# A change to a kernel

A Trainium2 kernel in Tile. Each change is traced through the code before it is run; then its result is given, and at the end why.

## The inputs

From the reference program:

~~~python
D_MODEL = 1024
BATCH = 1
SEQ = 256
DEPTH = 1
N_META = 16
CHUNK = 128
META_PAD = (-N_META) % CHUNK
RET_HEADS = 8
RET_DK = 64
RET_DV = 128
RET_QK_W = RET_HEADS * RET_DK
RET_V_W = RET_HEADS * RET_DV
MLA_HEADS = 8
MLA_Q_RANK = 384
MLA_KV_RANK = 256
MLA_NOPE = 64
MLA_ROPE = 32
MLA_DV = 64
MLA_QK = MLA_NOPE + MLA_ROPE
D_FF = ((-(-8 * D_MODEL // 3) + 255) // 256) * 256
ROPE_BASE = 10000.0
RMS_EPS = 1e-6
GN_EPS = 1e-5
SPLIT_SIZES = (RET_QK_W, RET_QK_W, RET_V_W, RET_V_W, MLA_Q_RANK, MLA_KV_RANK, MLA_ROPE, D_MODEL, D_MODEL)
SPLIT_IDX = tuple(int(s) for s in np.cumsum(SPLIT_SIZES)[:-1])
D_IN = int(sum(SPLIT_SIZES))
DEPTH_2 = 2
N_EVEN = (DEPTH_2 + 1) // 2
N_ODD = DEPTH_2 // 2
MIX_W = D_MODEL
A_WIDTH = MIX_W // 2
A_GROUPS = 8
A_GDIM = A_WIDTH // A_GROUPS
B_WIDTH = MIX_W // 2
B_HEADS = 8
B_HDIM = B_WIDTH // B_HEADS
QBLOCK = 128
C_HEADS = 4
C_V = MIX_W // C_HEADS
C_QK = C_V // 2
C_CHUNK = 128
CONV_W = 4
D_FF_2 = 4 * D_MODEL
EPS = 1e-6
def setup_inputs(seed=0):
    out = dict(first_inputs(seed))
    for name, value in second_inputs(seed + 1).items():
        if name != "x":
            out[name + "_2"] = value
    return out
def setup_inputs(seed=0):
    import zlib
    import numpy as np
    out = dict(_drawn_inputs(seed))
    spreads = {}
    factors = {'norm_mix_w': 2.985,
     'ret_gn_w': 6.405,
     'mla_q_norm_w': 8.0,
     'mla_kv_norm_w': 8.0,
     'norm_ffn_w': 3.245,
     'sg_ln_g_2': 3.972,
     'sg_ln_b_2': 8.0,
     'sb_q_norm_g_2': 5.48,
     'sb_k_norm_g_2': 5.459,
     'od_conv_b_2': 8.0,
     'od_i_b_2': 64.0,
     'od_out_norm_g_2': 3.643}
    for name, (base, spread) in spreads.items():
        noise = np.random.default_rng([zlib.crc32(name.encode()), seed]).standard_normal(out[name].shape)
        drawn = base * np.exp(spread * noise) if base else spread * noise
        out[name] = jnp.asarray(drawn.astype(out[name].dtype))
    for name, factor in factors.items():
        out[name] = (out[name] * factor).astype(out[name].dtype)
    return out
~~~

## The kernel

This version passes the check below. Parts that the changes do not touch are left out, as marked.

~~~python
import numpy as np
from contextlib import ExitStack
import concourse.bass as bass
import concourse.tile as tile
from concourse import mybir
F32 = mybir.dt.float32
F32R = mybir.dt.float32r
I32 = mybir.dt.int32
AF = mybir.ActivationFunctionType
ALU = mybir.AluOpType
AX = mybir.AxisListType
PSUM = bass.MemoryType.PSUM
D = 1024
T = 256
NM = 16
NA = T + NM
KT = [(0, 96), (96, 96), (192, 80)]
D_FF = 2816
BLK = 1024
SHIFT = 28
_S = np.cumsum([0, 512, 512, 1024, 1024, 384, 256, 32, 1024, 1024])
RQ, RK, RV, RG, CQ, CKV, KR, GRET, GMLA = [int(v) for v in _S[:-1]]
W_NAMES = ["w_in", "w_ret_out", "w_uq", "w_uk", "w_uv", "w_mla_out", "w_o", "w_ffn_gate", "w_ffn_up",
           "w_ffn_down", "ev_w_in_2", "ev_w_out_2", "mlp_w1_2", "mlp_w2_2", "od_w_in_2", "od_w_out_2"]
def _fm(name, layer, k0, nk, cols, group=2):
    out = []
    for g in range(0, len(cols), group):
        for kt in range(nk):
            for c in cols[g:g + group]:
                out.append((name, layer, k0 + kt * 128, c))
    return out
def _nat(name, layer, nk, c0, n):
    out = []
    for c in range(c0, c0 + n, 512):
        for kt in range(nk):
            out.append((name, layer, kt * 128, np.arange(c, c + 512)))
    return out
def _cols(c0, n):
    return [np.arange(c, c + 128) for c in range(c0, c0 + n, 128)]
def _uq_cols():
    nope = [np.concatenate([np.arange(h * 96, h * 96 + 64) for h in (2 * f, 2 * f + 1)]) for f in range(4)]
    rope = [np.concatenate([np.arange(h * 96 + 64, h * 96 + 96) for h in range(4 * f, 4 * f + 4)]) for f in range(2)]
    return nope + rope
def stream_plan():
    p = []
    p += _fm("w_in", 0, 0, 8, _cols(CKV, 256))
    p += [("w_in", 0, kt * 128, np.arange(KR, KR + 32)) for kt in range(8)]
    p += _fm("w_in", 0, 0, 8, _cols(CQ, 384), 3)
    p += _fm("w_in", 0, 0, 8, _cols(RK, 512), 1)
    p += _fm("w_in", 0, 0, 8, _cols(RQ, 512))
    p += _fm("w_in", 0, 0, 8, _cols(RV, 1024), 1)
    p += _fm("w_uk", 0, 0, 2, _cols(0, 512), 1)
    p += _nat("w_uv", 0, 2, 0, 512)
    p += _fm("w_uq", 0, 0, 3, _uq_cols())
    p += _nat("w_in", 0, 8, RG, 1024)
    p += _fm("w_in", 0, 0, 8, _cols(GRET, 1024))
    p += _fm("w_in", 0, 0, 8, _cols(GMLA, 1024))
    for g in range(4):
        p += _fm("w_ret_out", 0, 0, 8, _cols(g * 256, 256))
        p += _fm("w_mla_out", 0, 0, 4, _cols(g * 256, 256))
    p += _fm("w_o", 0, 0, 8, _cols(0, 1024))
    for f in range(22):
        for kt in range(8):
            for w in ("w_ffn_gate", "w_ffn_up"):
                p.append((w, 0, kt * 128, np.arange(f * 128, f * 128 + 128)))
    p += _fm("w_ffn_down", 0, 0, 22, _cols(0, 1024))
    p += _fm("ev_w_in_2", 0, 0, 8, _cols(1024, 512))
    p += _nat("ev_w_in_2", 0, 8, 512, 512)
    p += _fm("ev_w_in_2", 0, 0, 8, _cols(1536, 512))
    p += _fm("ev_w_in_2", 0, 0, 8, _cols(0, 512))
    p += _nat("ev_w_in_2", 0, 8, 2048, 512)
    p += _fm("ev_w_out_2", 0, 0, 4, _cols(0, 1024), 8)
    p += _fm("ev_w_out_2", 0, 512, 4, _cols(0, 1024))
    p += _fm("mlp_w1_2", 0, 0, 8, _cols(0, 4096))
    p += _fm("mlp_w2_2", 0, 0, 32, _cols(0, 1024))
    gates = np.full(64, -1)
    gates[0:4] = 3072 + np.arange(4)
    gates[32:36] = 3076 + np.arange(4)
    for h in range(4):
        p += _fm("od_w_in_2", 0, 0, 8, _cols(h * 128, 128) + _cols(512 + h * 128, 128))
        if h == 0:
            p += [("od_w_in_2", 0, kt * 128, gates) for kt in range(8)]
    p += _nat("od_w_in_2", 0, 8, 1024, 1024)
    p += _fm("od_w_in_2", 0, 0, 8, _cols(2048, 1024))
    p += _fm("od_w_out_2", 0, 0, 6, _cols(0, 1024), 8)
    p += _fm("od_w_out_2", 0, 768, 2, _cols(0, 1024))
    p += _fm("mlp_w1_2", 1, 0, 8, _cols(0, 4096))
    p += _fm("mlp_w2_2", 1, 0, 32, _cols(0, 768))
    p += _fm("mlp_w2_2", 1, 0, 32, _cols(768, 256), 1)
    return p
def place(plan):
    pos, offs = 0, []
    for _, _, _, cols in plan:
        w = len(cols)
        if pos // BLK != (pos + w - 1) // BLK:
            pos = (pos // BLK + 1) * BLK
        offs.append(pos)
        pos += w
    return offs, -(-pos // BLK)
PLAN = stream_plan()
OFFS, NBLK = place(PLAN)
def pack_weights(inp):
    out = np.zeros((128, NBLK * BLK), np.float32)
    for (name, layer, k0, cols), o in zip(PLAN, OFFS):
        w = inp[name][layer]
        if cols[0] >= 0 and cols[-1] - cols[0] == len(cols) - 1:
            out[:, o:o + len(cols)] = w[k0:k0 + 128, cols[0]:cols[-1] + 1]
        else:
            ok = np.nonzero(cols >= 0)[0]
            out[:, o + ok] = w[k0:k0 + 128, cols[ok]]
    return np.ascontiguousarray(out.reshape(128, NBLK, BLK).transpose(1, 0, 2))
VEC = [("g1", 8), ("gn", 8), ("qn", 3), ("kvn", 2), ("g2", 8), ("gf", 8), ("gm0", 8), ("gp0", 8), ("gm1", 8),
       ("gp1", 8), ("qg", 1), ("kg", 1), ("cw", 32), ("cb", 8), ("ib", 1), ("fb", 1), ("og", 8), ("df", 8), ("db", 8)]
# ... lines 114 to 117 left out
NVEC = _o
def _ft(v):
    return v.reshape(-1, 128).T
def pack_vec(i):
    rep = lambda v: np.broadcast_to(v[None], (128, v.shape[0]))
    d = {"g1": _ft(i["norm_mix_w"][0]), "gn": _ft(i["ret_gn_w"][0]), "qn": _ft(i["mla_q_norm_w"][0]),
         "kvn": _ft(i["mla_kv_norm_w"][0]), "g2": _ft(i["norm_ffn_w"][0]), "gf": _ft(i["norm_final_w"]),
         "gm0": _ft(i["mix_norm_g_2"][0]), "gp0": _ft(i["mlp_norm_g_2"][0]), "gm1": _ft(i["mix_norm_g_2"][1]),
         "gp1": _ft(i["mlp_norm_g_2"][1]), "qg": np.tile(i["sb_q_norm_g_2"][0], 2)[:, None],
         "kg": np.tile(i["sb_k_norm_g_2"][0], 2)[:, None],
         "cw": i["od_conv_w_2"][0].reshape(4, 8, 128).transpose(2, 1, 0).reshape(128, 32),
         "cb": _ft(i["od_conv_b_2"][0]), "ib": np.repeat(i["od_i_b_2"][0], 32)[:, None],
         "fb": np.repeat(i["od_f_b_2"][0], 32)[:, None], "og": _ft(i["od_out_norm_g_2"][0]),
         "df": rep(i["ret_decay_fwd"][0]), "db": rep(i["ret_decay_bwd"][0])}
    return np.ascontiguousarray(np.concatenate([d[n] for n, _ in VEC], 1))
def pack_even(i):
    w = i["sg_w_2"][0].transpose(2, 0, 1).reshape(128, 1024)
    b = np.repeat(i["sg_b_2"][0].reshape(4, 2, 1, 128), 64, 2).reshape(4, 128, 128).transpose(1, 0, 2).reshape(128, 512)
    g = np.broadcast_to(i["sg_ln_g_2"][0][None], (128, 512))
    c = np.broadcast_to(i["sg_ln_b_2"][0][None], (128, 512))
    return np.ascontiguousarray(np.concatenate([w, b, g, c], 1))
def constants():
    a = np.arange(128)
    k, m = a[:, None], a[None, :]
    eye = (k == m)
    rotm = np.zeros((128, 128))
# ... lines 144 to 147 left out
    tri01 = (k <= m)
    h4 = np.arange(4)[None, :]
    sel4 = (k == 32 * h4)
    spi = (k == h4)
# ... lines 152 to 162 left out
NCST = _o
def tables():
    pos = np.arange(NA, dtype=np.float32)
    def t(dim):
        half = dim // 2
        inv = (10000.0 ** (-np.arange(half) / half)).astype(np.float32)
        ang = (pos[:, None] * inv[None, :].astype(np.float32)).astype(np.float32)
        f = np.arange(128) % half
        return np.cos(ang).T[f], np.sin(ang).T[f]
# ... lines 172 to 176 left out
    rel = (q - 176 - p).astype(np.float32)
    return np.concatenate([cr, sr, cm, sm, np.maximum(rel, 0), np.maximum(-rel, 0)], 1).astype(np.float32)
class K:
    def __init__(s, ctx, tc, ap):
        s.tc, s.nc, s.ap = tc, tc.nc, ap
        E = ctx.enter_context
        s.p_const = E(tc.tile_pool(name="const", bufs=1))
        s.p_raw = E(tc.tile_pool(name="raw", bufs=5))
        s.p_hl = E(tc.tile_pool(name="hl", bufs=4))
        s.p_slot = E(tc.tile_pool(name="slot", bufs=1))
        s.p_wk = E(tc.tile_pool(name="wk", bufs=1))
        s.p_sm = E(tc.tile_pool(name="sm", bufs=4))
        s.ps_st = E(tc.tile_pool(name="psst", bufs=4, space=PSUM))
        s.ps_sd = E(tc.tile_pool(name="pssd", bufs=4, space=PSUM))
        s.cst = s.p_const.tile([128, 864], F32, name="cst")[:, :NCST]
        s.vec = s.p_const.tile([128, 192], F32, name="vec")[:, :NVEC]
        s.x = s.p_const.tile([128, 8, NA], F32, name="x")
        uv = lambda t: t[:, 12:12 + 2560].rearrange("p (k n) -> p k n", k=8)[:, :, :NA]
        s.uH = uv(s.p_const.tile([128, 2688], F32R, name="uH"))
        s.uL = uv(s.p_const.tile([128, 2688], F32R, name="uL"))
        s.si = 0
        s.blk = -1
        s.loaded = 0
        s.raws = []
        s.steps = []
        s.every = s.acc = 0.0
    def side(s, steps, every):
        s.steps += steps
        s.every = every
    def tick(s, n=1.0):
        s.acc += n
        while s.steps and s.acc >= s.every:
            s.acc -= s.every
            s.steps.pop(0)()
        if not s.steps:
            s.acc = 0.0
    def drain(s):
        while s.steps:
            s.steps.pop(0)()
    def c(s, n, a=0, b=None):
        o, w = COFF[n]
        return s.cst[:, o + a:o + (w if b is None else b)]
    def v(s, n, i=0, k=1):
        o, _ = VOFF[n]
        return s.vec[:, o + i:o + i + k]
    WK = {"e512": (512, 4), "w512": (544, 4), "w256": (272, 4), "ss": (512, 2), "sq": (544, 2), "rb": (256, 2), "rrb": (256, 1), "P": (288, 4), "cva": (256, 1), "cvb": (256, 1)}
    def wk(s, w=512, tag="w512"):
        z, bufs = s.WK[tag]
        return s.p_wk.tile([128, z], F32, tag=tag, name=tag, bufs=bufs)[:, :w]
    def slot(s, i, shape, dt=F32, off=None):
        if off is None:
            off = SHIFT if dt == F32R else 0
        n = 1
        for d in shape[1:]:
            n *= d
        t = s.p_slot.tile([shape[0], -(-(n + off) // 64) * 64], dt, tag=f"s{i}", name=f"s{i}")[:, off:off + n]
        names = "abcd"[:len(shape) - 1]
        if len(names) == 1:
            return t
        return t.rearrange(f"p ({' '.join(names)}) -> p {' '.join(names)}", **dict(zip(names, shape[1:])))
    def sm(s, w, tag="sm"):
        return s.p_sm.tile([128, w], F32, tag=tag, name=tag, bufs=2 if w >= 8 else 4)
    def pst(s):
        return s.ps_st.tile([128, 512], F32, tag="st", name="st")
    def psd(s):
        return s.ps_sd.tile([128, 512], F32, tag="sd", name="sd")
    def mm(s, out, l, r, start, stop):
        s.nc.tensor.matmul(out, lhsT=l, rhs=r, start=start, stop=stop, skip_group_check=True)
    def transpose(s, out, a, n=128):
        s.nc.tensor.transpose(out, a, s.c("eye", 0, n)[:n])
    def take(s, name, width):
        n, _, _, cols = PLAN[s.si]
        assert n == name and len(cols) == width, (n, name, len(cols), width)
        o = OFFS[s.si]
        s.si += 1
        nc = s.nc
        if o // BLK != s.blk:
            s.blk = o // BLK
            if s.blk >= s.loaded:
                s.load()
            raw = s.raws.pop(0)
            s.H = s.p_hl.tile([128, BLK], F32R, tag="H", name="H")
            s.L = s.p_hl.tile([128, BLK], F32R, tag="L", name="L")
            n = 512 if s.blk < 2 else BLK
            for c in range(0, BLK, n):
                s.h_copy = nc.scalar.copy(s.H[:, c:c + n], raw[:, c:c + n])
                nc.vector.tensor_sub(s.L[:, c:c + n], raw[:, c:c + n], s.H[:, c:c + n].bitcast(F32))
        q = o % BLK
        return s.H[:, q:q + width], s.L[:, q:q + width]
    def load(s, n=BLK):
        raw = s.p_raw.tile([128, BLK], F32, tag="raw", name="raw")
        for c in range(0, BLK, n):
            s.nc.sync.dma_start(out=raw[:, c:c + n], in_=s.ap["wpack"][s.loaded][:, c:c + n])
        s.raws.append(raw)
        s.loaded += 1
    def mm3(s, out, wh, wl, xh, xl, first, last):
        s.mm(out, wh, xh, first, False)
        s.mm(out, wh, xl, False, False)
        s.mm(out, wl, xh, False, last)
    def fm(s, names, nk, outs, H, L, width=128, starts=None, k0=0, last=True):
        for kt in range(k0, nk):
            for i, (n, o) in enumerate(zip(names, outs)):
                wh, wl = s.take(n, width)
                s.mm3(o, wh, wl, H(kt), L(kt), kt == 0 and (starts is None or starts[i]), last and kt == nk - 1)
                s.tick(width / 128.0)
    def fm2(s, name, nk, H, L, name2=None):
        p = s.pst().rearrange("p (f n) -> p f n", f=2)
        s.fm((name, name2 or name), nk, (p[:, 0], p[:, 1]), H, L, starts=(True, False))
        return p
    def nat(s, name, nk, H, L, rows, width=512):
        ps = [s.pst() for _ in rows]
        for kt in range(nk):
            wh, wl = s.take(name, width)
            for p, (t0, n) in zip(ps, rows):
                h, l = H(kt)[:, t0:t0 + n], L(kt)[:, t0:t0 + n]
                s.mm(p[:n], h, wh, kt == 0, False)
                s.mm(p[:n], l, wh, False, False)
                s.mm(p[:n], h, wl, False, kt == nk - 1)
            s.tick(2.0 * len(rows))
        return ps
    def split(s, hi, lo, src):
        s.nc.scalar.copy(hi, src)
        s.nc.vector.tensor_sub(lo, src, hi.bitcast(F32))
    def split_scaled(s, hi, lo, src, g):
        s.nc.scalar.activation(hi, src, AF.Copy, scale=g)
        s.nc.vector.scalar_tensor_tensor(lo, src, g, hi.bitcast(F32), ALU.mult, ALU.subtract)
    def rpow(s, out, ms, scale, eps, n):
        nc = s.nc
        t = s.sm(16, "rp")[:out.shape[0], :n]
        nc.vector.tensor_scalar(t, ms, scale, eps, ALU.mult, ALU.add)
        nc.gpsimd.tensor_tensor(out, t, s.c("mhalf", 0, n)[:out.shape[0]], ALU.pow)
    def u_tile(s, kt, g, m=NM):
        s.split_scaled(s.uH[:, kt, m:], s.uL[:, kt, m:], s.x[:, kt, m:], g)
    def stats(s, ss, k2, src=None):
        nc = s.nc
        xs = s.x[:, k2:k2 + 2, NM:] if src is None else src
        v = lambda t: t.rearrange("p (a n) -> p a n", a=2)[:, :, :T]
        if k2 == 0:
            nc.gpsimd.tensor_mul(ss, xs, xs)
        elif k2 < 6:
            q = v(s.wk(2 * NA, "sq"))
            nc.gpsimd.tensor_mul(q, xs, xs)
            nc.gpsimd.tensor_add(ss, ss, q)
            if k2 == 4:
                nc.gpsimd.tensor_add(ss[:, 0], ss[:, 0], ss[:, 1])
        else:
            q = v(s.wk(2 * NA, "sq"))
            nc.vector.tensor_mul(q, xs, xs)
            nc.vector.tensor_add(q[:, 0], q[:, 0], q[:, 1])
            nc.vector.tensor_add(ss[:, 0], ss[:, 0], q[:, 0])
    def colsum(s, parts, tiles):
        p = s.psd()
        for j, (t0, n) in enumerate(tiles):
            for a, z in enumerate(parts):
                s.mm(p[:n, j:j + 1], z[:, t0:t0 + n], s.c("one"), a == 0, a == len(parts) - 1)
        return p
    def bcast(s, out, cols, tiles, m=128):
        p = s.psd()
        for j, (t0, n) in enumerate(tiles):
            s.mm(p[:m, t0:t0 + n], cols[:n, j:j + 1].to_broadcast([n, m]), s.c("eye", 0, n)[:n], True, True)
        nt = tiles[-1][0] + tiles[-1][1]
        if out is None:
            return p[:m, :nt]
        s.nc.scalar.copy(out, p[:m, :nt])
    TT = [(0, 128), (128, 128)]
    def new_ss(s):
        return s.wk(2 * T, "ss").rearrange("p (a n) -> p a n", a=2)
    def rstd(s):
        r = s.sm(2, "rstd")
        rb = s.wk(T, "rb")
        ss = s.ss
        def a():
            p = s.colsum([ss[:, 0]], s.TT)
            s.rpow(r, p[:, 0:2], 1.0 / D, 1e-6, 2)
        s.side([a, lambda: s.bcast(rb, r, s.TT)], 4)
        return r, rb
    def U(s, m=NM):
        return (lambda kt: s.uH[:, kt, m:]), (lambda kt: s.uL[:, kt, m:])
    def b2(s, rb):
        n = rb.shape[1]
        return rb.rearrange("p (o n) -> p o n", o=1).to_broadcast([128, 2, n])
    def mixer1(s):
        nc, ap = s.nc, s.ap
        dma = nc.sync.dma_start
        one = s.sm(1, "warm")
        wz = s.wk(256, "w256")
        nc.vector.memset(wz, 0.0)
        pz = s.psd()
        wz = wz.bitcast(F32R)
        for i in range(WARM):
            s.mm(pz[:, 0:256], wz[:, 0:128], wz, True, True)
        nc.gpsimd.memset(one, 1.0)
        nc.scalar.activation(one, one, AF.Exp)
        tabs = s.slot(17, [128, 4 * NA])
        rel = s.slot(18, [128, 896])
        dma(out=s.x[:, 0:2], in_=ap["xT"][:, 0:2])
        dma(out=s.vec, in_=ap["vec"])
        s.load(512)
        dma(out=s.x[:, 2:4], in_=ap["xT"][:, 2:4])
        dma(out=s.x[:, 4:6], in_=ap["xT"][:, 4:6])
        s.load(512)
        dma(out=s.x[:, 6:8], in_=ap["xT"][:, 6:8])
        s.load()
        dma(out=s.cst, in_=ap["cst"])
        dma(out=tabs, in_=ap["tabs"][:, :4 * NA])
        s.load()
        dma(out=rel, in_=ap["tabs"][:, 4 * NA:])
        s.load()
        tab = [tabs[:, i * NA:(i + 1) * NA] for i in range(4)]
        relp, relm = rel[:, :448], rel[:, 448:]
        H, L = s.U(0)
        Ht, Lt = s.U()
        for kt in range(8):
            s.u_tile(kt, s.v("g1", kt), 0)
        ckvH = s.slot(0, [128, 2, NA], F32R)
        ckvL = s.slot(1, [128, 2, NA], F32R)
        ps = [s.pst()[:, :NA], s.pst()[:, :NA]]
        s.fm(("w_in",) * 2, 8, ps, H, L)
        sq = s.slot(5, [128, 2, NA])
        for f in range(2):
            s.split_scaled(ckvH[:, f], ckvL[:, f], ps[f], s.v("kvn", f))
            nc.scalar.activation(sq[:, f], ps[f], AF.Square)
        nc.gpsimd.tensor_add(sq[:, 0], sq[:, 0], sq[:, 1])
        pkr = s.pst()[:32, :NA]
        s.fm(("w_in",), 8, (pkr,), H, L, 32)
        sg, sv = s.slot(2, [128, 4, NA]), s.slot(7, [128, 2, NA])
        for k2 in (0, 2):
            nc.gpsimd.tensor_mul(sg[:, k2:k2 + 2], s.x[:, k2:k2 + 2], s.x[:, k2:k2 + 2])
        nc.gpsimd.tensor_add(sg[:, 0:2], sg[:, 0:2], sg[:, 2:4])
        with s.tc.issue_after(s.h_copy.ins):
            for q, k2 in ((sv, 4), (sg[:, 2:4], 6)):
                nc.scalar.activation(q, s.x[:, k2:k2 + 2], AF.Square)
        for q in (sg[:, 0:2], sg[:, 2:4]):
            nc.vector.tensor_add(sv, sv, q)
        nc.vector.tensor_add(sv[:, 0], sv[:, 0], sv[:, 1])
        akr = s.wk()[:32, :NA]
        nc.scalar.copy(akr, pkr)
        r96 = s.p_const.tile([128, 3], F32, name="r96")
        r128 = s.p_const.tile([128, 2], F32, name="r128")
        rb = s.p_const.tile([128, NA], F32, name="rb1")
        cosr = s.p_const.tile([128, NA], F32, name="cosr")
        sinr = s.p_const.tile([128, NA], F32, name="sinr")
        Km = [s.slot(3, [96, 4, NA]), s.slot(4, [96, 4, NA])]
        rk96 = s.p_const.tile([128, 3], F32, name="rk96")
        rkb = s.p_const.tile([128, NA], F32, name="rkb")
        def factors():
            p = s.colsum([sv[:, 0]], KT + [(NM, 128), (NM + 128, 128)])
            t96 = s.sm(4, "t96")
            nc.vector.memset(t96, 1.0)
            nc.vector.tensor_scalar(t96[:96, 0:2], p[:96, 0:2], 1.0 / D, 1e-6, ALU.mult, ALU.add)
            nc.vector.tensor_scalar(t96[:80, 2:3], p[:80, 2:3], 1.0 / D, 1e-6, ALU.mult, ALU.add)
            nc.gpsimd.tensor_tensor(r96, t96[:, 0:3], s.c("mhalf", 0, 3), ALU.pow)
            s.rpow(r128, p[:, 3:5], 1.0 / D, 1e-6, 2)
        def factors2():
            s.bcast(rb, r96, KT)
            nc.vector.tensor_mul(cosr, tab[0], rb)
            nc.vector.tensor_mul(sinr, tab[1], rb)
        def kv_factor():
            p = s.colsum([sq[:, 0]], KT)
            r2 = s.sm(3, "r2")
            nc.vector.tensor_mul(r2, r96, r96)
            t = s.sm(4, "t96")
            nc.vector.memset(t, 1.0)
            nc.vector.scalar_tensor_tensor(t[:96, 0:2], p[:96, 0:2], 1.0 / 256, r2[:96, 0:2], ALU.mult, ALU.mult)
            nc.vector.scalar_tensor_tensor(t[:80, 2:3], p[:80, 2:3], 1.0 / 256, r2[:80, 2:3], ALU.mult, ALU.mult)
            nc.vector.tensor_scalar_add(t[:, 0:3], t[:, 0:3], 1e-6)
            nc.gpsimd.tensor_tensor(t[:, 0:3], t[:, 0:3], s.c("mhalf", 0, 3), ALU.pow)
            nc.vector.tensor_mul(rk96, t[:, 0:3], r96)
        def kv_factor2():
            s.bcast(rkb, rk96, KT)
        def key_rope():
            p2 = s.psd()[:32, :NA]
            s.mm(p2, s.c("rotm", 0, 32)[:32], akr, True, True)
            t1 = s.wk()[:32, :NA]
            nc.vector.tensor_mul(t1, akr, tab[2][:32])
            t2 = s.wk()[:32, :NA]
            nc.vector.tensor_mul(t2, p2, tab[3][:32])
            nc.vector.tensor_add(t1, t1, t2)
            nc.vector.tensor_mul(Km[0][64:96, 0], t1, rb[:32])
            o3 = lambda z, n: z.rearrange("p (o n) -> p o n", o=1).to_broadcast([z.shape[0], n, z.shape[1]])
            nc.gpsimd.tensor_copy(Km[0][64:96, 1:4], o3(Km[0][64:96, 0], 3))
            nc.gpsimd.tensor_copy(Km[1][64:96, 0:4], o3(Km[0][64:96, 0], 4))
        s.side([factors, factors2, kv_factor, key_rope, kv_factor2], 6)
        cqH = s.slot(6, [128, 3, T], F32R)
        cqL = s.slot(16, [128, 3, T], F32R)
        pq = s.pst().rearrange("p (f n) -> p f n", f=2)
        pq2 = s.pst()[:, :T]
        s.fm(("w_in",) * 3, 8, (pq[:, 0], pq[:, 1], pq2), Ht, Lt, starts=(True, False, True))
        sqq = s.slot(15, [128, 3, T])
        for f, z in enumerate((pq[:, 0], pq[:, 1], pq2)):
            s.split_scaled(cqH[:, f], cqL[:, f], z, s.v("qn", f))
            nc.scalar.activation(sqq[:, f], z, AF.Square)
        nc.gpsimd.tensor_add(sqq[:, 0], sqq[:, 0], sqq[:, 1])
        nc.gpsimd.tensor_add(sqq[:, 0], sqq[:, 0], sqq[:, 2])
        qs = s.p_const.tile([128, 2], F32, name="qs")
        nqs = s.p_const.tile([128, 2], F32, name="nqs")
        def q_factor():
            p = s.colsum([sqq[:, 0]], s.TT)
            r2 = s.sm(2, "r2")
            nc.vector.tensor_mul(r2, r128, r128)
            t = s.sm(4, "t96")[:, 0:2]
            nc.vector.scalar_tensor_tensor(t, p[:, 0:2], 1.0 / 384, r2, ALU.mult, ALU.mult)
            nc.vector.tensor_scalar_add(t, t, 1e-6)
            nc.gpsimd.tensor_tensor(t, t, s.c("mhalf", 0, 2), ALU.pow)
            nc.vector.scalar_tensor_tensor(qs, t, 96.0 ** -0.5, r128, ALU.mult, ALU.mult)
            nc.vector.tensor_scalar_mul(nqs, qs, -1.0)
        s.side([q_factor], 6)
        rk = s.slot(7, [128, 4, NA])
        for f in range(4):
            p = s.pst()[:, :NA]
            s.fm(("w_in",), 8, (p,), H, L)
            sw = s.wk()[:, :NA]
            for b in range(0, 128, 32):
                nc.scalar.activation(sw[b ^ 32:(b ^ 32) + 32], p[b:b + 32], AF.Copy, scale=0.125)
            t1 = s.wk()[:, :NA]
            nc.vector.scalar_tensor_tensor(t1, p, 0.125, cosr, ALU.mult, ALU.mult)
# ... lines 493 to 495 left out
        ee = s.p_const.tile([128, 16], F32, name="ee")
        nc.scalar.activation(ee, s.v("df", 0, 16), AF.Exp)
        nc.gpsimd.tensor_scalar(ee, ee, -1.0, None, ALU.mult)
        Ems = {}
        def decay(g):
            Em = Ems[g] = s.slot(10 + g % 2, [128, 2, 448])
            for i in range(2):
                h = 2 * g + i
                w = s.wk(448, "sq")[:96]
                nc.scalar.activation(Em[:96, i], relp[:96], AF.Exp, scale=ee[:96, h:h + 1])
                nc.scalar.activation(w, relm[:96], AF.Exp, scale=ee[:96, 8 + h:9 + h])
                nc.gpsimd.tensor_mul(Em[:96, i], Em[:96, i], w)
        for g in range(2):
            ps = s.fm2("w_in", 8, Ht, Lt)
            sw = s.wk().rearrange("p (f n) -> p f n", f=2)
            for b in range(0, 128, 32):
                nc.scalar.copy(sw[b ^ 32:(b ^ 32) + 32], ps[b:b + 32])
            t1 = s.wk().rearrange("p (f n) -> p f n", f=2)
            nc.vector.tensor_mul(t1, ps, s.b2(cosr[:, NM:]))
# ... lines 515 to 518 left out
        comb = s.p_const.tile([128, 2, 8], F32, name="comb")
        Vcs, Ss = {}, {}
        def center(g, i, vt):
            def f():
                if i == 0:
                    Vcs[g] = s.slot(12 + g % 2, [96, 2, 3, 128])
                Vc = Vcs[g]
                pv = s.psd()[:96, :384].rearrange("p (j d) -> p j d", j=3)
                for j in range(3):
                    s.transpose(pv[:, j], vt[:, 96 * j:96 * j + 96])
                vm = s.sm(3, "vmean")[:96]
                nc.vector.tensor_reduce(vm, pv, AX.X, ALU.add)
                vm3 = vm.rearrange("p (j o) -> p j o", o=1).to_broadcast([96, 3, 128])
                nc.vector.scalar_tensor_tensor(Vc[:, i], vm3, -1.0 / 128, pv, ALU.mult, ALU.add)
            return f
        KSs, QSs = {}, {}
        def stack(g):
            def f():
                KS = KSs[g] = s.slot((2, 20)[g % 2], [128, 2, NA], F32R)
                QS = QSs[g] = s.slot((9, 5)[g % 2], [128, 2, 2, T], F32R)
                for e in range(2):
                    r, o = slice(64 * e, 64 * e + 64), slice(64 - 64 * e, 128 - 64 * e)
                    nc.scalar.copy(KS[r, e], rk[r, g])
                    nc.scalar.copy(QS[r, 0, e], rq[r, g])
                    nc.scalar.copy(QS[o, 0, e], rq[r, g])
                    nc.gpsimd.memset(QS[o, 1, e].bitcast(F32), 0.0)
                    nc.vector.tensor_sub(KS[o, e], rk[r, g], KS[r, e].bitcast(F32))
                    nc.vector.tensor_sub(QS[r, 1, e], rq[r, g], QS[r, 0, e].bitcast(F32))
            return f
        def scores(g, j):
            def f():
                t0, n = KT[j]
                p = s.psd()
                for e in range(2):
                    for a in range(2):
                        s.mm(p[:n, T * e:T * e + T], KSs[g][:, e, t0:t0 + n], QSs[g][:, a, e], e + a == 0, a == 1)
                o = 192 - 96 * j
                S = Ss[g, j] = s.wk(512, "e512").rearrange("p (h n) -> p h n", h=2)
                nc.vector.tensor_mul(S[:n], p[:n].rearrange("p (h n) -> p h n", h=2), Ems[g][:n, :, o:o + T])
            return f
# ... lines 559 to 599 left out
        ps = s.nat("w_uv", 2, cH, cL, KT)
# ... lines 601 to 608 left out
        ps = s.fm2("w_uq", 3, cH, cL)
        aq = s.wk().rearrange("p (f n) -> p f n", f=2)
        nc.scalar.copy(aq, ps)
        def q_rope():
            p2 = s.psd().rearrange("p (f n) -> p f n", f=2)
            for i in range(2):
                s.mm(p2[:, i], s.c("rotm"), aq[:, i], True, True)
            t2 = s.wk().rearrange("p (f n) -> p f n", f=2)
            nc.gpsimd.tensor_mul(aq, aq, s.b2(tab[2][:, NM:]))
            nc.vector.tensor_mul(t2, p2, s.b2(tab[3][:, NM:]))
            for f in range(2):
                for i in range(4):
                    r = slice(32 * i, 32 * i + 32)
                    nc.vector.tensor_add(Qm[f][64:96, i], aq[r, f], t2[r, f])
        mT = [s.slot(0, [128, 4, T], F32R), s.slot(1, [128, 4, T], F32R)]
        Ps, PTs = {}, {}
        def soft(h, q):
            def f():
                p = s.psd()[:, :NA]
                s.mm(p, Qm[h // 4][:, h % 4, q * 128:q * 128 + 128], Km[h // 4][:, h % 4], True, True)
                mx = s.sm(4, "mx")
                nc.vector.tensor_reduce(mx[:, 0:1], p, AX.X, ALU.max)
                nc.vector.tensor_mul(mx[:, 1:2], mx[:, 0:1], nqs[:, q:q + 1])
                P = Ps[h, q] = s.wk(288, "P")
                nc.gpsimd.memset(P[:, NA:], 0.0)
                nc.scalar.activation(P[:, :NA], p, AF.Exp, bias=mx[:, 1:2], scale=qs[:, q:q + 1], accum_out=mx[:, 2:3])
                nc.vector.reciprocal(mx[:, 3:4], mx[:, 2:3])
                nc.vector.tensor_scalar_mul(P[:, :NA], P[:, :NA], mx[:, 3:4])
            return f
        def trans(h, q):
            def f():
                if q == 0:
                    PTs[h] = s.slot((8, 9, 12)[h % 3], [96, 3, T])
                P, pt = Ps[h, q], PTs[h]
                pp = s.psd()[:96, :384].rearrange("p (j n) -> p j n", j=3)
                for j in range(3):
                    s.transpose(pp[:, j], P[:, 96 * j:96 * j + 96])
                nc.scalar.copy(pt[:, :, q * 128:q * 128 + 128], pp)
            return f
        def pv(hp):
            def f():
                po = s.psd()[:, :T]
                for j, (t0, n) in enumerate(KT):
                    for i in range(2):
                        h = 2 * hp + i
                        s.mm(po[64 * i:64 * i + 64], vm[j][:n, 64 * h:64 * h + 64], PTs[h][:n, j], j == 0, j == 2)
                s.split(mT[0][:, hp], mT[1][:, hp], po)
            return f
# ... lines 657 to 669 left out
        def gate_T(hg, i2):
            def f():
                p = s.psd().rearrange("p (h n) -> p h n", h=2)
                for i in range(2):
                    for q in range(2):
                        d = 2 * i2 + i
                        s.transpose(p[:, i, 128 * q:128 * q + 128], on[hg][:, q, 128 * d:128 * d + 128])
                for i in range(2):
                    d = 2 * i2 + i
                    s.split_scaled(yH[hg][:, d], yL[hg][:, d], p[:, i], s.v("gn", 4 * hg + d))
            return f
# ... lines 681 to 709 left out
        MH = [s.slot(8, [128, 4, T], F32R), s.slot(9, [128, 4, T], F32R)]
        ML = [s.slot(3, [128, 4, T], F32R), s.slot(4, [128, 4, T], F32R)]
# ... lines 712 to 723 left out
        s.residual("w_o", 8, M_h, M_l, 0.5, "g2")
    def residual(s, name, nk, H, L, scale, gain, final=False, ahead=0):
        nc = s.nc
        if gain:
# ... lines 728 to 755 left out
    def ffn1(s):
        nc = s.nc
        r, rb = s.rstd()
        H, L = s.U()
# ... lines 760 to 790 left out
        def a():
            p = s.colsum([s.ss[:, 0]], s.TT)
            s.rpow(rf, p[:, 0:2], 1.0 / D, 1e-6, 2)
            p = s.colsum([s.ss2[:, 0]], s.TT)
            nc.vector.tensor_mul(t, rf, rf)
            nc.vector.scalar_tensor_tensor(t, p[:, 0:2], 1.0 / D, t, ALU.mult, ALU.mult)
            nc.vector.tensor_scalar_add(t, t, 1e-6)
            nc.gpsimd.tensor_tensor(rr, t, s.c("mhalf", 0, 2), ALU.pow)
            nc.vector.tensor_mul(rr, rr, rf)
            nc.vector.tensor_mul(rr2, rr, rr)
        def b():
            s.bcast(rrb, rr, s.TT)
            s.bcast(rfb, rf, s.TT)
        def c():
            for g in range(4):
                xs = s.x[:, 2 * g:2 * g + 2, NM:]
                nc.gpsimd.tensor_mul(xs, xs, s.b2(rfb))
        return [a, b, c]
    def even(s):
# ... lines 810 to 816 left out
        H, L = s.U()
        rr = s.p_const.tile([128, 2], F32, name="rr")
        rrb = s.p_const.tile([128, T + 48], F32, name="rrb")[:, :T]
# ... lines 820 to 830 left out
        def head_sums(w):
            def f():
                pr = s.psd()
                for t in range(4):
                    s.mm(pr[32 * t:32 * t + 32, :T], s.c("selqk"), sqs[w][:, t], True, True)
                rows[w] = s.wk(T, "w256")
                nc.scalar.copy(rows[w], pr[:, :T])
            return f
# ... lines 839 to 872 left out
        def st_scores(hp):
            def f():
                fk = fac["k"]
                Z = Zs[hp] = s.slot(14 + hp, [128, 2, 384])
                S = Ss[hp] = s.slot((8, 6)[hp % 2], [128, 2, 384])
# ... lines 878 to 892 left out
        def st_suffix(hp):
            def f():
                Z, S = Zs[hp], Ss[hp]
                u0 = s.psd().rearrange("p (h n) -> p h n", h=2)
                s.mm(u0, s.c("negtri"), S[:, :, 0:256], True, False)
                s.mm(u0[:, :, 128:256], s.c("mone").to_broadcast([128, 128]), S[:, :, 256:384], False, True)
                u1 = s.psd()[:, :T].rearrange("p (h n) -> p h n", h=2)
                s.mm(u1, s.c("negtri"), S[:, :, 256:384], True, True)
                nc.vector.tensor_add(Z[:, :, 0:256], u0, Z[:, :, 0:256])
                nc.vector.tensor_add(Z[:, :, 256:384], u1, Z[:, :, 256:384])
                nc.scalar.activation(Z, Z, AF.Exp)
            return f
        def st_out(hp):
            def f():
                Z = Zs[hp]
                po = s.psd()[:, :T]
                for i in range(2):
                    h = 2 * hp + i
                    s.mm(po[64 * i:64 * i + 64], V[:, 0, 64 * h:64 * h + 64], Z[:, i, 0:256], True, False)
                for i in range(2):
                    h = 2 * hp + i
                    s.mm(po[64 * i:64 * i + 64, 128:256], V[:, 1, 64 * h:64 * h + 64], Z[:, i, 256:384], False, True)
                s.split(yH[1][:, hp], yL[1][:, hp], po)
            return f
        GC = 0.7978845608028654
        def gelu2(dst, z):
            w = s.wk(512, "w512")
            if len(z.shape) == 3:
                w = w.rearrange("p (f n) -> p f n", f=2)
            nc.scalar.activation(w, z, AF.Square)
            nc.vector.tensor_scalar(w, w, GC * 0.044715, GC, ALU.mult, ALU.add)
            nc.gpsimd.tensor_mul(w, w, z)
            nc.vector.tensor_scalar_max(w, w, -20.0)
            nc.scalar.activation(w, w, AF.Exp, scale=-2.0)
            nc.scalar.activation(w, w, AF.Ln, bias=s.c("one"))
            nc.scalar.activation(w, w, AF.Exp, scale=-1.0)
            nc.vector.scalar_tensor_tensor(dst, w, 2.0, z, ALU.mult, ALU.mult)
        def project(w, dst, gname):
            for g in range(2):
                ps = s.fm2("ev_w_in_2", 8, H, L)
                nc.scalar.activation(dst[:, 2 * g:2 * g + 2], ps, AF.Copy, scale=s.v(gname))
                nc.scalar.activation(sqs[w][:, 2 * g:2 * g + 2], ps, AF.Square)
# ... lines 935 to 956 left out
        ps = s.nat("ev_w_in_2", 8, H, L, s.TT)
# ... lines 958 to 979 left out
        V = s.slot(9, [128, 2, 512])
        s.steps[0:0] = [spatial(0), spatial(1)]
        s.side([st_suffix(3)], 6)
        ps = s.nat("ev_w_in_2", 8, H, L, s.TT)
# ... lines 984 to 986 left out
        s.side([st_out(i) for i in range(4)], 3)
# ... lines 988 to 990 left out
    def mlp(s, gain, final=False):
        nc = s.nc
        r, rb = s.rstd()
        H, L = s.U()
# ... lines 995 to 1004 left out
    def odd(s):
        nc = s.nc
        r, rb = s.rstd()
        H, L = s.U()
# ... lines 1009 to 1057 left out
        def gate_cols():
            pc = s.psd()
            for j in range(2):
                s.mm(pc[:, 4 * j:4 * j + 4], cc[:, 128 * j:128 * j + 128], s.c("sel4"), True, True)
                s.mm(pc[:, 8 + 4 * j:12 + 4 * j], em[:, 128 * j:128 * j + 128], s.c("sel4"), True, True)
            nc.vector.tensor_copy(ccol, pc[:, 0:16])
            s.split(Mr[:, 0], Mr[:, 1], M)
        def weights(h):
            def f():
                w = wt[h // 2][:, h % 2]
                pb = s.psd()[:, :T]
                for i in range(2):
                    s.mm(pb, sel4r[:, h:h + 1].to_broadcast([128, 128]), Mr[:, i], i == 0, i == 1)
                nc.vector.tensor_scalar(w[:, 0:256], pb, ccol[:, h:h + 1], 0.0, ALU.subtract, ALU.max)
                nc.vector.tensor_scalar(w[:, 256:384], pb[:, 128:256], ccol[:, 4 + h:5 + h], 0.0, ALU.subtract, ALU.max)
                nc.scalar.activation(w, w, AF.Exp, scale=-1.0)
                for o in (0, 256):
                    nc.gpsimd.tensor_mul(w[:, o:o + 128], w[:, o:o + 128], s.c("tri01"))
            return f
        SC = 0.25 * 128.0 ** -0.5
# ... lines 1078 to 1080 left out
            def f():
                w, S = wt[h // 2][:, h % 2], sw[h // 2][:, h % 2]
                if h == 0:
                    pd.append(s.psd().rearrange("p (f n) -> p f n", f=2))
                p = s.psd()[:, :384]
                s.mm(p[:, 0:256], qk[1][:, h, 0:128], qk[0][:, h], True, True)
                s.mm(p[:, 256:384], qk[1][:, h, 128:256], qk[0][:, h, 128:256], True, True)
                nc.vector.scalar_tensor_tensor(S, p, SC, w, ALU.mult, ALU.mult)
                o = slice(32 * h, 32 * h + 32)
                s.mm(pd[0][o, 0], ones32, S[:, 0:256], True, False)
                s.mm(pd[0][o, 0, 128:256], ones32, S[:, 256:384], False, True)
            return f
        sqs = {}
        def num(h):
            def f():
                S = sw[h // 2][:, h % 2]
                pn = s.psd().rearrange("p (f n) -> p f n", f=2)
                for i in range(2):
                    d = 256 * h + 128 * i
                    s.mm(pn[:, i], V[0][:, d:d + 128], S[:, 0:256], True, False)
                    s.mm(pn[:, i, 128:256], V[1][:, d:d + 128], S[:, 256:384], False, True)
                sq = sqs[h] = s.wk(512).rearrange("p (f n) -> p f n", f=2)
                nc.scalar.activation(sq, pn, AF.Square)
                for i in range(2):
                    f = 2 * h + i
                    nc.scalar.activation(nm[f // 4][:, f % 4], pn[:, i], AF.Copy, scale=s.v("og", f))
            return f
        def num_ms(h):
            def f():
                o = slice(32 * h, 32 * h + 32)
                for i in range(2):
                    s.mm(pd[0][o, 1], ones32, sqs[h][:, i], i == 0, i == 1)
            return f
        rows = []
        def factor_rows():
            rows.append(s.wk(512))
            nc.scalar.activation(rows[0][:, 0:T], pd[0][:, 0], AF.Abs)
            nc.scalar.copy(rows[0][:, T:], pd[0][:, 1])
        def factor():
            pt = s.psd()
            for i in range(4):
                s.transpose(pt[:, 128 * i:128 * i + 128], rows[0][:, 128 * i:128 * i + 128])
            den, ms = [pt[:, 256 * i:256 * i + 256].rearrange("p (c r) -> p c r", r=32)[:, :, 0] for i in range(2)]
            nc.vector.scalar_tensor_tensor(fcol, den, 1e17, ccol[:, 8:16], ALU.min, ALU.max)
            nc.vector.tensor_mul(fcol, fcol, fcol)
            nc.vector.scalar_tensor_tensor(fcol, fcol, 256e-6, ms, ALU.mult, ALU.add)
            nc.gpsimd.tensor_tensor(fcol, fcol, s.c("mhalf", 0, 8), ALU.pow)
        def gated(h):
            def f():
                k = 2 * (h % 2)
                z = og[h // 2][:, k:k + 2]
                pb = s.psd()[:, :T]
                for j in range(2):
                    s.mm(pb[:, 128 * j:128 * j + 128], fcol[:, 4 * j + h:4 * j + h + 1].to_broadcast([128, 128]), s.c("eye"),
                         True, True)
                nc.vector.scalar_tensor_tensor(z, z, 8.0, s.b2(pb), ALU.mult, ALU.mult)
                s.split(yH[h // 2][:, k:k + 2], yL[h // 2][:, k:k + 2], z)
            return f
        qk_head(0)
        p = s.pst()[:64, :T]
        s.fm(("od_w_in_2",), 8, (p,), H, L, 64)
        nc.vector.tensor_mul(gs[0:64, 0], p, rb[:64])
        s.side([gate_chain, gate_cols] + [weights(h) for h in range(4)] + [scores(0)], 5)
        for h in range(1, 4):
            qk_head(h)
            s.steps.append(scores(h))
        V = [s.slot(6, [128, 1024]), s.slot(7, [128, 1024])]
        for cch in range(2):
# ... lines 1149 to 1152 left out
            if cch == 0:
                s.side([num(0), num(1), num_ms(0), num_ms(1)], 4)
        s.side([num(2), num(3), num_ms(2), num_ms(3), factor_rows, factor], 2)
        yH = [s.slot(12, [128, 4, T], F32R), s.slot(13, [128, 4, T], F32R)]
        yL = [s.slot(14, [128, 4, T], F32R), s.slot(15, [128, 4, T], F32R)]
# ... lines 1158 to 1166 left out
        s.drain()
        y_h = lambda kt: yH[kt // 4][:, kt % 4]
        y_l = lambda kt: yL[kt // 4][:, kt % 4]
        s.residual("od_w_out_2", 8, y_h, y_l, 1.0, "gp1", ahead=6)
    def newton_rsqrt(s, parts, scale=1.0):
        nc = s.nc
        for y, v, t in parts:
            nc.vector.tensor_scalar(y.bitcast(I32), v.bitcast(I32), -0.5, 1597463007.0, ALU.mult, ALU.add)
        for i in range(3):
            c = scale if i == 2 else 1.0
            for y, v, t in parts:
                nc.vector.tensor_mul(t, y, y)
            for y, v, t in parts:
                nc.vector.scalar_tensor_tensor(t, t, -0.5 * c, v, ALU.mult, ALU.mult)
            for y, v, t in parts:
                nc.vector.scalar_tensor_tensor(y, t, 1.5 * c, y, ALU.add, ALU.mult)
WARM = 19
def body(ctx, tc, ap):
    k = K(ctx, tc, ap)
    k.mixer1()
    k.drain()
    k.ffn1()
    k.even()
    k.mlp("gm1")
    k.odd()
    k.mlp(None, True)
    assert k.si == len(PLAN)
def host_arrays(inputs):
    i = {n: np.asarray(a) for n, a in inputs.items()}
    h = np.concatenate([i["meta_tokens"], i["x"][0]], 0)
    for n in W_NAMES:
        assert i[n].dtype == np.float32
    return {"xT": np.ascontiguousarray(h.T.reshape(8, 128, NA).transpose(1, 0, 2)), "vec": pack_vec(i), "cst": constants(),
            "tabs": tables(), "even": pack_even(i), "wpack": pack_weights(i)}
def kernel(**inputs):
    import concourse.bacc as _bacc
    from concourse.bass_utils import run_bass_kernel_spmd as _run
    nc = _bacc.Bacc("TRN2", target_bir_lowering=False, num_devices=1, dynamic_dma_scratch_size=4096)
    arrays, ap = {}, {}
    for n, a in host_arrays(inputs).items():
        arrays["in_" + n] = a
        ap[n] = nc.dram_tensor("in_" + n, a.shape, F32, kind="ExternalInput").ap()
    ap["yT"] = nc.dram_tensor("out_yT", (128, 8, T), F32, kind="ExternalOutput").ap()
    with tile.TileContext(nc, schedule_with_timeline_sim=True) as tc, ExitStack() as ctx:
        body(ctx, tc, ap)
    r = _run(nc, [arrays], core_ids=[0])
    y = r.results[0]["out_yT"]
    return np.ascontiguousarray(y.transpose(1, 0, 2).reshape(D, T).T)[None]
~~~

## The check

Each version is built for the chip and then run in the instruction-level simulator with its race detector on. The run must end, and the outputs must be finite and agree with the reference within bounds. A version can fail by a data race, a semaphore race, a deadlock, NaN or inf, wrong values, a read of memory that it has not written, or a refusal by the build. The simulator fills memory that was never written with NaN and refuses most reads of bytes that still belong to an earlier tile. Tile gives a tile its slot at its first write; tiles of one tag take their slots in the order in which the code first writes them, while other ready work may be reordered; a deadlock over slots is found when the kernel is built.

## Change 1, to the kernel above

~~~diff
--- before.py
+++ after.py
@@ -43,9 +43,8 @@
     return nope + rope
 def stream_plan():
     p = []
-    p += _fm("w_in", 0, 0, 8, _cols(CKV, 256))
+    p += _fm("w_in", 0, 0, 8, _cols(CKV, 256) + _cols(CQ, 384), 5)
     p += [("w_in", 0, kt * 128, np.arange(KR, KR + 32)) for kt in range(8)]
-    p += _fm("w_in", 0, 0, 8, _cols(CQ, 384), 3)
     p += _fm("w_in", 0, 0, 8, _cols(RK, 512), 1)
     p += _fm("w_in", 0, 0, 8, _cols(RQ, 512))
     p += _fm("w_in", 0, 0, 8, _cols(RV, 1024), 1)
@@ -97,6 +96,7 @@
         offs.append(pos)
         pos += w
     return offs, -(-pos // BLK)
+FIRST = {0: [(0, 384), (384, 1024)], 1: [(0, 512), (512, 1024)]}
 PLAN = stream_plan()
 OFFS, NBLK = place(PLAN)
 def pack_weights(inp):
@@ -257,16 +257,16 @@
             raw = s.raws.pop(0)
             s.H = s.p_hl.tile([128, BLK], F32R, tag="H", name="H")
             s.L = s.p_hl.tile([128, BLK], F32R, tag="L", name="L")
-            n = 512 if s.blk < 2 else BLK
-            for c in range(0, BLK, n):
-                s.h_copy = nc.scalar.copy(s.H[:, c:c + n], raw[:, c:c + n])
-                nc.vector.tensor_sub(s.L[:, c:c + n], raw[:, c:c + n], s.H[:, c:c + n].bitcast(F32))
+            for a, b in FIRST.get(s.blk, [(0, BLK)]):
+                nc.scalar.copy(s.H[:, a:b], raw[:, a:b])
+                nc.vector.tensor_sub(s.L[:, a:b], raw[:, a:b], s.H[:, a:b].bitcast(F32))
         q = o % BLK
         return s.H[:, q:q + width], s.L[:, q:q + width]
-    def load(s, n=BLK):
+    def load(s, queues=None):
         raw = s.p_raw.tile([128, BLK], F32, tag="raw", name="raw")
-        for c in range(0, BLK, n):
-            s.nc.sync.dma_start(out=raw[:, c:c + n], in_=s.ap["wpack"][s.loaded][:, c:c + n])
+        cuts = FIRST[s.loaded] if queues else [(0, BLK)]
+        for (a, b), q in zip(cuts, queues or [s.nc.sync]):
+            q.dma_start(out=raw[:, a:b], in_=s.ap["wpack"][s.loaded][:, a:b])
         s.raws.append(raw)
         s.loaded += 1
     def mm3(s, out, wh, wl, xh, xl, first, last):
@@ -365,23 +365,22 @@
         wz = wz.bitcast(F32R)
         for i in range(WARM):
             s.mm(pz[:, 0:256], wz[:, 0:128], wz, True, True)
+        tabs = s.slot(17, [128, 4 * NA])
+        rel = s.slot(18, [128, 896])
+        xt = lambda a, b: dma(out=s.x[:, a:b], in_=ap["xT"][:, a:b])
+        xt(0, 1)
+        dma(out=s.vec, in_=ap["vec"])
+        s.load((nc.scalar, nc.sync))
         nc.gpsimd.memset(one, 1.0)
         nc.scalar.activation(one, one, AF.Exp)
-        tabs = s.slot(17, [128, 4 * NA])
-        rel = s.slot(18, [128, 896])
-        dma(out=s.x[:, 0:2], in_=ap["xT"][:, 0:2])
-        dma(out=s.vec, in_=ap["vec"])
-        s.load(512)
-        dma(out=s.x[:, 2:4], in_=ap["xT"][:, 2:4])
-        dma(out=s.x[:, 4:6], in_=ap["xT"][:, 4:6])
-        s.load(512)
-        dma(out=s.x[:, 6:8], in_=ap["xT"][:, 6:8])
+        for k in range(1, 7, 2):
+            xt(k, k + 2)
+            s.load()
+        xt(7, 8)
+        dma(out=s.cst, in_=ap["cst"])
         s.load()
-        dma(out=s.cst, in_=ap["cst"])
         dma(out=tabs, in_=ap["tabs"][:, :4 * NA])
-        s.load()
         dma(out=rel, in_=ap["tabs"][:, 4 * NA:])
-        s.load()
         tab = [tabs[:, i * NA:(i + 1) * NA] for i in range(4)]
         relp, relm = rel[:, :448], rel[:, 448:]
         H, L = s.U(0)
@@ -390,23 +389,33 @@
             s.u_tile(kt, s.v("g1", kt), 0)
         ckvH = s.slot(0, [128, 2, NA], F32R)
         ckvL = s.slot(1, [128, 2, NA], F32R)
+        cqH = s.slot(6, [128, 3, T], F32R)
+        cqL = s.slot(16, [128, 3, T], F32R)
         ps = [s.pst()[:, :NA], s.pst()[:, :NA]]
-        s.fm(("w_in",) * 2, 8, ps, H, L)
+        pq = s.pst().rearrange("p (f n) -> p f n", f=2)
+        zq = [pq[:, 0], pq[:, 1], s.pst()[:, :T]]
+        for kt in range(8):
+            for o, u in [(o, (H, L)) for o in ps] + [(o, (Ht, Lt)) for o in zq]:
+                wh, wl = s.take("w_in", 128)
+                s.mm3(o, wh, wl, u[0](kt), u[1](kt), kt == 0 and o is not zq[1], kt == 7)
         sq = s.slot(5, [128, 2, NA])
         for f in range(2):
             s.split_scaled(ckvH[:, f], ckvL[:, f], ps[f], s.v("kvn", f))
             nc.scalar.activation(sq[:, f], ps[f], AF.Square)
+        sqq = s.slot(15, [128, 3, T])
+        for f, z in enumerate(zq):
+            s.split_scaled(cqH[:, f], cqL[:, f], z, s.v("qn", f))
+            nc.scalar.activation(sqq[:, f], z, AF.Square)
         nc.gpsimd.tensor_add(sq[:, 0], sq[:, 0], sq[:, 1])
-        pkr = s.pst()[:32, :NA]
+        nc.gpsimd.tensor_add(sqq[:, 0], sqq[:, 0], sqq[:, 1])
+        nc.gpsimd.tensor_add(sqq[:, 0], sqq[:, 0], sqq[:, 2])
+        pkr = s.psd()[:32, :NA]
         s.fm(("w_in",), 8, (pkr,), H, L, 32)
-        sg, sv = s.slot(2, [128, 4, NA]), s.slot(7, [128, 2, NA])
-        for k2 in (0, 2):
-            nc.gpsimd.tensor_mul(sg[:, k2:k2 + 2], s.x[:, k2:k2 + 2], s.x[:, k2:k2 + 2])
-        nc.gpsimd.tensor_add(sg[:, 0:2], sg[:, 0:2], sg[:, 2:4])
-        with s.tc.issue_after(s.h_copy.ins):
-            for q, k2 in ((sv, 4), (sg[:, 2:4], 6)):
-                nc.scalar.activation(q, s.x[:, k2:k2 + 2], AF.Square)
-        for q in (sg[:, 0:2], sg[:, 2:4]):
+        sg, sv = s.slot(2, [128, 6, NA]), s.slot(7, [128, 2, NA])
+        qs = [sv] + [sg[:, k:k + 2] for k in (0, 2, 4)]
+        for k2, q in zip((0, 2, 4, 6), qs):
+            nc.scalar.activation(q, s.x[:, k2:k2 + 2], AF.Square)
+        for q in qs[1:]:
             nc.vector.tensor_add(sv, sv, q)
         nc.vector.tensor_add(sv[:, 0], sv[:, 0], sv[:, 1])
         akr = s.wk()[:32, :NA]
@@ -456,18 +465,6 @@
             o3 = lambda z, n: z.rearrange("p (o n) -> p o n", o=1).to_broadcast([z.shape[0], n, z.shape[1]])
             nc.gpsimd.tensor_copy(Km[0][64:96, 1:4], o3(Km[0][64:96, 0], 3))
             nc.gpsimd.tensor_copy(Km[1][64:96, 0:4], o3(Km[0][64:96, 0], 4))
-        s.side([factors, factors2, kv_factor, key_rope, kv_factor2], 6)
-        cqH = s.slot(6, [128, 3, T], F32R)
-        cqL = s.slot(16, [128, 3, T], F32R)
-        pq = s.pst().rearrange("p (f n) -> p f n", f=2)
-        pq2 = s.pst()[:, :T]
-        s.fm(("w_in",) * 3, 8, (pq[:, 0], pq[:, 1], pq2), Ht, Lt, starts=(True, False, True))
-        sqq = s.slot(15, [128, 3, T])
-        for f, z in enumerate((pq[:, 0], pq[:, 1], pq2)):
-            s.split_scaled(cqH[:, f], cqL[:, f], z, s.v("qn", f))
-            nc.scalar.activation(sqq[:, f], z, AF.Square)
-        nc.gpsimd.tensor_add(sqq[:, 0], sqq[:, 0], sqq[:, 1])
-        nc.gpsimd.tensor_add(sqq[:, 0], sqq[:, 0], sqq[:, 2])
         qs = s.p_const.tile([128, 2], F32, name="qs")
         nqs = s.p_const.tile([128, 2], F32, name="nqs")
         def q_factor():
@@ -480,7 +477,7 @@
             nc.gpsimd.tensor_tensor(t, t, s.c("mhalf", 0, 2), ALU.pow)
             nc.vector.scalar_tensor_tensor(qs, t, 96.0 ** -0.5, r128, ALU.mult, ALU.mult)
             nc.vector.tensor_scalar_mul(nqs, qs, -1.0)
-        s.side([q_factor], 6)
+        s.side([factors, factors2, kv_factor, key_rope, kv_factor2, q_factor], 6)
         rk = s.slot(7, [128, 4, NA])
         for f in range(4):
             p = s.pst()[:, :NA]
@@ -1180,7 +1177,7 @@
                 nc.vector.scalar_tensor_tensor(t, t, -0.5 * c, v, ALU.mult, ALU.mult)
             for y, v, t in parts:
                 nc.vector.scalar_tensor_tensor(y, t, 1.5 * c, y, ALU.add, ALU.mult)
-WARM = 19
+WARM = 14
 def body(ctx, tc, ap):
     k = K(ctx, tc, ap)
     k.mixer1()
~~~

### Trace

**Step 1. The diff, hunk by hunk.**
- `stream_plan`: the CKV (2) and CQ (3) column tiles become one group of 5 per kt; the CQ entry after KR goes.
- `FIRST`: cut tables for blocks 0 and 1.
- `take`: H/L of blocks 0 and 1 are filled by the cuts; `s.h_copy` is no longer set.
- `load`: takes `queues`; tag `raw`, 5 bufs.
- Prologue: `xT` comes as 1, 2, 2, 2, 1 tiles; block 0 is loaded from two queues.
- Projection: one loop into `ps[0]`, `ps[1]`, `zq[0..2]`, tag `st`, four banks; slots 6, 16 and 15 are written earlier.
- `pkr` moves from tag `st` to `sd`.
- Squares: `sg` (slot 2) grows to [128, 6, NA]; all squares go to ScalarE; the `issue_after` block goes.
- The `side` call with five steps ahead of the CQ projection goes, with that projection's `s.fm`; one `side` call with six steps stands just before the `rk` loop.
- `WARM` goes from 19 to 14.

**Step 2. Does the packed stream match the takes?**
`_fm(..., 5)` emits, for each kt, ckv0, ckv1, cq0, cq1, cq2. The loop `for o, u in [... ps] + [... zq]` takes five tiles of width 128 per kt in that order. For kt=0 the offsets are 0 to 512; for kt=1 they are 640, 768, 896, then 1024 and 1152 in block 1; for kt=7 the last is 39*128 = 4992, which ends at 5120 = 5 blocks. KR follows with 8 × 32 = 256 columns. Before, it was 16 tiles, 256 columns, then 24 tiles, so the total is 5376 both ways and later offsets stand. The assert in `take` holds.

**Step 3. Are the raw and H/L bytes all written?**
`cuts = FIRST[s.loaded] if queues` with `s.loaded` 0 gives (0,384) on ScalarE's queue and (384,1024) on SP's, together 1024 columns. The other loads use (0,1024). The load count is 1 + 3 (k=1,3,5) + 1 = 5, equal to the 5 raw buffers and to the old count. Block 5 finds `s.blk >= s.loaded` and loads in turn. The copies (0,384)+(384,1024) and (0,512)+(512,1024) cover H and L. Both queues are HWDGE, with no cast. Two DMAs write disjoint bytes, and Tile supplies each consumer's waits.

**Step 4. Is every tile of `s.x` loaded?**
`xt(0,1)`, then (1,3), (3,5), (5,7), then `xt(7,8)`: eight tiles, all before the `u_tile` calls in program order. `vec` is loaded before `s.v("g1", kt)` is read. `cst` is loaded before its first reader, the colsum in `factors`.

**Step 5. PSUM banks and start flags.**
`ps` takes two `st` banks, `pq` the third, the tile in `zq[2]` the fourth: four of four, none used before. Could the shared bank of `pq` lose a partial sum? At kt=0 `zq[0]` starts with start=True and clears the bank's bits; `zq[1]` has start=False because `o is not zq[1]` is false for it. By the Trainium skill's PSUM page, a matmul without the first flag overwrites where the bit is clear and adds where it is set, so columns 256 to 511 are overwritten once and then accumulated. No later kt starts again. The identity test works, as the comprehension carries the same object. The sums are sound.

**Step 6. `pkr` on `sd`.**
The `sd` tag holds `pz` from the warm-up and now `pkr`. `pkr` is written by the KR matmuls and read by `nc.scalar.copy(akr, pkr)`, before any side step asks for an `sd` bank. Four slots suffice.

**Step 7. Squares and names.**
`sv` gets x[0:2], and `sg` pairs 0, 2, 4 get x[2:4], x[4:6], x[6:8]; three adds sum them into `sv`. Each is written before its read. `qs` is first a list, then rebound to the const tile before `q_factor` or `soft` runs, so the closures see the tile. Slot 2 may grow by at most 544*4 = 2176 bytes per partition; the total cannot be formed, as some slots are in left-out lines. Whether a left-out line reads `s.h_copy` is also not shown.

**Step 8. Do the side steps still run ahead of what reads their outputs?**
`tick` pops one step each time `acc` reaches `every`. The new projection loop has no tick, and during the KR `s.fm` the list is empty, so `if not s.steps: s.acc = 0.0` leaves acc at 0. Then `s.side([factors, factors2, kv_factor, key_rope, kv_factor2, q_factor], 6)` sets every = 6, with no step run yet.

The `rk` loop, f = 0: `s.fm(("w_in",), 8, (p,), H, L)` ticks 128/128 = 1.0 eight times. At tick 6 `factors` runs and acc falls to 0; after tick 8 acc is 2. Exactly one step has run. `factors` writes `r96` and `r128` only.

Next come the `sw` activations, which touch only `p`, then `nc.vector.scalar_tensor_tensor(t1, p, 0.125, cosr, ALU.mult, ALU.mult)`. `cosr` is written only by `nc.vector.tensor_mul(cosr, tab[0], rb)` in `factors2`.

**Step 9. When does `factors2` run?**
For f = 1, acc starts at 2 and reaches 6 at that loop's fourth tick, the twelfth overall. That is after the f = 0 read in program order. For f = 3 the count reaches 32 ticks, so five steps have run by then. Only f = 0 reads too early, but it reads all 272 columns of `cosr`.

**Step 10. Could anything close this?**
Before the change, five steps were queued at 6 ahead of the CQ projection, whose `s.fm` ticks 8 × 3 = 24 times: `factors` at 6, `factors2` at 12, `kv_factor` at 18, `key_rope` at 24. So `cosr` existed before f = 0. The diff removes that carrier. Could Tile reorder the write ahead of the read? Its dependencies follow the code's order: the read comes first and the later write becomes a write-after-read, so no schedule supplies the values. `cosr` comes from `p_const` under its own name, and no other printed line writes it. No left-out line lies between the `fm` call and the read.

**Step 11. Neighbouring effects.**
`key_rope` and `kv_factor2` run at ticks 24 and 30, inside the `rk` loop. `q_factor` comes at tick 36, in the RQ projection that follows, before `soft` can need `qs`. The shorter warm-up changes timing only.

**Step 12. Weighing.**
The stream order, DMA cuts, banks and start flags close. The slot 2 growth and the hidden use of `h_copy` stay open with no evidence against them. The certain fault is the first `rk` tile multiplying by `cosr` before any instruction has written it, since only one of the six steps has been popped. It holds on every schedule. The forecast is that this first meets the check as a read of memory never written, ahead of any NaN that it would carry on to the output.

Verdict before the run: it reads memory that it has not written, or goes out of bounds (chance of passing: 3 in 100).

### Result

The version read memory that it had not written, or went out of bounds.

~~~text
RuntimeError: Attempt to read data for sbuf tensor cosr_360 (id: 45) accessed memory that's uninitialized
~~~

## Trying a fix

Steps 8 to 10 of the trace found this fault: the read of `cosr_360` that the message calls uninitialized is the f = 0 multiply, with only `factors` run after eight ticks at `every` 6. The repair must run `factors2` earlier. A rate of 1 also keeps `kv_factor2` ahead of f = 0's left-out lines, as before the change.

~~~diff
--- before.py
+++ after.py
@@ -478,5 +478,5 @@
             nc.vector.scalar_tensor_tensor(qs, t, 96.0 ** -0.5, r128, ALU.mult, ALU.mult)
             nc.vector.tensor_scalar_mul(nqs, qs, -1.0)
-        s.side([factors, factors2, kv_factor, key_rope, kv_factor2, q_factor], 6)
+        s.side([factors, factors2, kv_factor, key_rope, kv_factor2, q_factor], 1)
         rk = s.slot(7, [128, 4, NA])
         for f in range(4):
~~~

With `acc` at 0, the six steps run at the first six of the eight ticks for f = 0, so `cosr` and `sinr` are written before the multiply that reads them. The writes of `rk` to slot 7 still follow the read of `sv`. No tile is added; the six steps ask for `sd` banks closer together, but each is released by its readers. A left-out line that appends steps at the old rate remains a small risk, as does a hidden second fault. Chance of passing: 88 in 100.

The patched version passed the check.

The run confirms that `every` at 1 cures the fault in this check; the patched version was not run on a chip. The six steps now come in code order before the f = 0 multiply. The first two would do for that multiply, and the patch gives up the spacing of the other four among the later matmuls, while the merged projection stays. For that multiply alone a rate of up to 4 would do, since two steps would then run within the eight ticks. Whether the left-out lines after it also need the later steps is not shown, so the printed code does not prove that the rate must be 1.

## Why change 1 failed

The rule comes from the code and the message: a tile's writer must precede its reader in traced order, and Tile tracks dependencies on that order. Before the change, the ticks of the separate CQ projection protected the read. A chip would be harmed (not run): by the code, the read comes before any write of the tile, so the first key tile would be scaled by leftover SBUF bytes.

The trace in hindsight. The forecast was right. Steps 8 to 10 decided it.

Step 7 is false in "at most 544*4 = 2176 bytes": `slot` rounds to 64 elements, so `sg` goes from 1088 to 1664 elements, 576*4 = 2304 bytes per partition.

Step 7 left two doubts on left-out lines, the slot space and a hidden reader of `h_copy`. The patched version keeps both edits and passes, which settles them for the check.

To carry over. When a change removes or replaces a loop that ticks deferred steps, or moves the call that queues them, recount the ticks before each read of what those steps write, and compare with the step's place in the queue times `every`.
